# A change to a kernel

A Trainium2 kernel in raw Bass. Each change is traced through the code before it is run; then its result is given, and at the end why.

## The inputs

From the reference program:

~~~python
D_MODEL = 1024
BATCH = 1
SEQ = 256
DEPTH = 2
DEC_BATCH = 8
DEC_SEQ = 8
PAST_LEN = 1024
PAGE_SIZE = 128
N_META = 16
EPS = 1e-6
POOL_WINDOWS = (2, 4, 8, 16)
N_POOL_GROUPS = len(POOL_WINDOWS)
POOL_GROUP = D_MODEL // N_POOL_GROUPS
POOL_BUF = max(POOL_WINDOWS) - 1
N_HEADS = 16
Q_LORA = 384
KV_LORA = 256
QK_NOPE = 64
QK_ROPE = 32
V_HEAD = 64
ROPE_BASE = 10000.0
Q_BLOCK = 128
ATTN_SCALE = (QK_NOPE + QK_ROPE) ** -0.5
D_FF = 2816
N_EXPERTS = 8
TOP_K = 2
N_POOL_LAYERS = (DEPTH + 1) // 2
N_ATTN_LAYERS = DEPTH // 2
kernel_name = 'hybrid_pool_mla_moe_step'
~~~

The reference program's inputs, by name, type and shape:

~~~text
x_prompt: float32 [1, 256, 1024]
x_sample: float32 [8, 8, 1024]
cache_ckv: float32 [1, 81, 128, 256]
cache_kpe: float32 [1, 81, 128, 32]
state_pool: float32 [1, 8, 15, 1024]
page_table: int32 [8, 8]
meta_tokens: float32 [16, 1024]
g_mix: float32 [2, 1024]
g_ffn: float32 [2, 1024]
g_final: float32 [1024]
pool_w: float32 [1, 4, 256, 256]
pool_scale: float32 [1, 1024]
mla_w_in: float32 [1, 1024, 672]
mla_g_q: float32 [1, 384]
mla_g_kv: float32 [1, 256]
mla_w_uq: float32 [1, 384, 1536]
mla_w_uk: float32 [1, 256, 16, 64]
mla_w_uv: float32 [1, 256, 16, 64]
mla_w_o: float32 [1, 1024, 1024]
ffn_w_gate: float32 [1, 1024, 2816]
ffn_w_up: float32 [1, 1024, 2816]
ffn_w_down: float32 [1, 2816, 1024]
moe_w_router: float32 [1, 1024, 8]
moe_b_router: float32 [1, 8]
moe_w_gate: float32 [1, 8, 1024, 2816]
moe_w_up: float32 [1, 8, 1024, 2816]
moe_w_down: float32 [1, 8, 2816, 1024]
~~~

## The kernel

This version passes the check below. Parts that the changes do not touch are left out, as marked.

~~~python
from contextlib import ExitStack
import numpy as np
import concourse.bass as bass
from concourse import mybir
F32 = mybir.dt.float32
F32R = mybir.dt.float32r
BF16 = mybir.dt.bfloat16
I32 = mybir.dt.int32
ALU = mybir.AluOpType
ACT = mybir.ActivationFunctionType
AX = mybir.AxisListType
P = 128
D = 1024
KD = D // P
SEQ, META, NB, NS = 256, 16, 8, 8
SMP = NB * NS
TP = SEQ + META
T = SMP + TP
NT = 3
TT = T // NT
# ... lines 21 to 25 left out
QL, KL, NOPE, ROPE, VH = 384, 256, 64, 32, 64
HALF = ROPE // 2
QH = NOPE + ROPE
KV = KL + ROPE
PROJ = QL + KL + ROPE
# ... lines 31 to 37 left out
MAXI = 2 * T // CAP + NE
NEG = -1e30
LOW = -3e38
CW = 256
NC = FF // CW
UNIT = KD * CW
# ... lines 44 to 50 left out
CHUNKS = ((0, 1024), (1024, 1024), (2048, 768))
# ... lines 52 to 68 left out
GU1, DN0, GU2, DN1, GU0, DN2 = (ITER.index(u[0]) for u in (gate_up_units(1), down_units(0), gate_up_units(2), down_units(1),
# ... lines 70 to 72 left out
def landed(i, last=False):
    order = LAST if last else ITER
    slot = (NF + i) % RING
    every = sum(transfers(u) for k, u in enumerate(ITER) if (NF + k) % RING == slot)
    here = sum(transfers(u) for k, u in enumerate(order[:i + 1]) if (NF + k) % RING == slot)
# ... lines 78 to 83 left out
PAIR_DONE = {AU.index(("head", 2 * p + 1)): p for p in range(H // 2)}
_W = [("ident", 128), ("upper", TT), ("iota", 128), ("part", 1), ("mask", 2 * P), ("maskt", TP), ("maskd", NS),
      ("cos", NT * HALF), ("sin", NT * HALF), ("ridx", NE), ("tri", NE * NE), ("steps", NE * NT), ("slots", MAXI + 2), ("tokens", NT)]
_WP = [("pm0", 4 * P), ("plow", 4 * BUF2), ("pm1", 4 * P), ("pstate", 4 * SMP)]
COL, NCOL, NPOOL = {}, 0, 0
for _k, _w in _W:
    COL[_k] = (NCOL, NCOL + _w)
    NCOL += _w
for _k, _w in _WP:
# ... lines 93 to 98 stand in the diff
        (pooling if name[0] == "p" and name != "part" else c)[:a.shape[0], COL[name][0]:COL[name][1]] = a.reshape(a.shape[0], -1)
    put("ident", np.eye(P))
    put("upper", np.triu(np.ones((TT, TT)), 1))
    put("iota", np.tile(np.arange(P), (P, 1)))
    put("part", np.arange(P)[:, None] - (CAP - 1))
# ... lines 104 to 125 left out
    for g, w in enumerate(WINDOWS):
# ... lines 127 to 141 left out
def program(nc, a, o):
    ctx = ExitStack()
    top = [16640]
    def place(name, shape, dtype, off=None):
        n = 4 * int(np.prod(shape[1:]))
        if off is None:
            off = top[0]
            top[0] += (n + 31) // 32 * 32
        return nc.alloc_sbuf_tensor_at(name, shape, dtype, offset=off)
    X = place("X", [TT, NT, D], F32)
    H_OFF = top[0]
    HN = place("HN", [TT, NT, D], F32)
    HT_OFF = top[0]
    HTH = place("HTH", [P, KD, T], F32R)
    CN = place("CN", [P, NCOL], F32)
    SCR_OFF = top[0]
    SCR = place("SCR", [P, D], F32)
    G_OFF = top[0]
    G = [place(f"G{i}", [TT, D], F32) for i in range(3)]
    GQ_OFF = top[0]
    GQ = place("GQ", [TT, QL], F32)
# ... lines 163 to 169 stand in the diff
    PAGES = place("PAGES", [1, NB * NPG], I32)
    WR = place("WR", [P, KD, NE], F32)
    BR = place("BR", [TT, NE], F32)
    NHALF = place("NHALF", [TT, 2], F32)
    A = top[0]
# ... lines 175 to 195 left out
    HTL = get("HTL", [P, KD, T], F32R)
    SG = get("SG", [P, T])
    AF = get("AF", [P, T])
    AH = get("AH", [P, 2, T], F32R)
    AL = get("AL", [P, 2, T], F32R)
    get = area()
    get.cur[0] = FFN_END
    DTL = get("DTL", [P, KD, T], F32R)
# ... lines 204 to 206 left out
    PW = get("PW", [P, KD, 256])
    PWL = place("PWL", [P, KD, 256], F32R, get.cur[0] - 8 * D)
    CPF = get("CPF", [P, NPOOL])
    PWH = place("PWH", [P, KD, 256], F32R, A + 9 * 4 * UNIT)
# ... lines 211 to 213 left out
    DTH = place("DTH", [P, KD, T], F32R, HT_OFF)
    PSC = place("PSC", [P, D], F32, G_OFF + 4 * D)
# ... lines 216 to 231 left out
    QTR = get("QTR", [QH, H, T])
# ... lines 233 to 237 left out
    QLL = [place(f"QLL{c}", [P, NB, H * NS], F32R, off) for c, off in enumerate((SCR_OFF, S7 + 4 * NPG * KC))]
# ... lines 239 to 299 left out
    GC = get("GC", [P, 1], F32)
# ... lines 301 to 310 left out
    HND = nc.dram_tensor("tokens_normed", (1 + T, D), F32, kind="Internal").ap()
    XD = nc.dram_tensor("tokens_added", (CAP + T, D), F32, kind="Internal").ap()
    PS = ctx.enter_context(nc.psum_tensor("PS", [P, 8, 512], F32))
    def sem(name):
        return ctx.enter_context(nc.semaphore(name))
    def cn(name, rows=P):
        return (CP if name in dict(_WP) else CN)[0:rows, COL[name][0]:COL[name][1]]
    ident = cn("ident")
    x_in = [sem(f"x_in{t}") for t in range(NT)]
# ... lines 320 to 322 left out
    gain0_in, pool_in, pool_w_in = sem("gain0_in"), sem("pool_in"), sem("pool_w_in")
# ... lines 324 to 327 left out
    win_in, wuq_in, wuk_in, wuv_in, wo_in = (sem(n) for n in ("win_in", "wuq_in", "wuk_in", "wuv_in", "wo_in"))
    cache_in = [sem(f"cache_in{i}") for i in range(3)]
    knew_in = sem("knew_in")
    squares, normed = sem("squares"), sem("normed")
    turned = {i: sem(f"turned{i}") for i in (1, 2, 3)}
    turned_act = {i: sem(f"turned_act{i}") for i in (1, 2, 3)}
    turned_dve = {i: sem(f"turned_dve{i}") for i in (1, 2, 3)}
    pool_mm, pool_act, pool_dve, pool_y, pool_out = (sem(n) for n in ("pool_mm", "pool_act", "pool_dve", "pool_y", "pool_out"))
    pool_high, pool_low, pool_w_high, pool_w_scaled = (sem(n) for n in ("pool_high", "pool_low", "pool_w_high", "pool_w_scaled"))
    pool_c_in, pool_table = sem("pool_c_in"), sem("pool_table")
    x_pooled, x_dense, x_mixed, x_added = (sem(n) for n in ("x_pooled", "x_dense", "x_mixed", "x_added"))
    gate_mm, silu_done, act_made, act_high, act_low = (
        sem(n) for n in ("gate_mm", "silu_done", "act_made", "act_high", "act_low"))
    stored, y_out = sem("stored"), sem("y_out")
    dve_step = sem("dve_step")
    act_step = sem("act_step")
    inverse_root, inverse_root_qk = sem("inverse_root"), sem("inverse_root_qk")
    pool_step = sem("pool_step")
# ... lines 346 to 361 left out
        sem(n) for n in ("k_mm", "k_ev", "kpe_copied", "v_mm", "v_ev", "uk_t", "uk_ev", "ql_mm", "ql_ev"))
    s_mm, s_nm, s_exp, s_norm, s_pt, s_ptc, s_o, s_oc = (
        sem(n) for n in ("s_mm", "s_nm", "s_exp", "s_norm", "s_pt", "s_ptc", "s_o", "s_oc"))
    d_ct, d_cte_act, d_cte_dve, d_s, d_nm, d_exp, d_pt, d_ptc_act, d_ptc_dve, d_o, d_ol, d_olt, d_olc = (
        sem(n) for n in ("d_ct", "d_cte_act", "d_cte_dve", "d_s", "d_nm", "d_exp", "d_pt", "d_ptc_act",
                         "d_ptc_dve", "d_o", "d_ol", "d_olt", "d_olc"))
# ... lines 368 to 370 left out
        sem(n) for n in ("r_mm", "r_cnt_mm", "r_dve", "r_act", "items_known"))
    i_idx, i_ix, i_iy, i_xn, i_xt, i_xh, i_xl, i_sg, i_a, i_t, i_ath, i_atl, i_y, y_stored = (
        sem(n) for n in ("i_idx", "i_ix", "i_iy", "i_xn", "i_xt", "i_xh", "i_xl", "i_sg", "i_a", "i_t", "i_ath", "i_atl", "i_y", "y_stored"))
# ... lines 374 to 376 left out
    def load_dense(sp, c, slot):
        cols = slice(c * CW, (c + 1) * CW)
        if c >= RING_D:
            sp.wait_ge(unit_used, 3 * (c - RING_D) + 2)
        for g, w in enumerate(("ffn_w_gate", "ffn_w_up")):
            sp.dma_start(PAIR[slot][:, :, g, :], a[w][0, :, cols].rearrange("(k p) f -> p k f", p=P)).then_inc(gu_in[slot], 16)
        if c >= RING_D:
            sp.wait_ge(unit_used, 3 * (c - RING_D) + 3)
        sp.dma_start(RAW[3 * slot + 2][:, :].rearrange("p (j d) -> p j d", d=D),
                     a["ffn_w_down"][0, cols, :].rearrange("(j p) d -> p j d", p=P)).then_inc(dn_in[slot], 16)
# ... lines 387 to 405 left out
    def dense_high(u):
        return UH[2][:, :] if u == 2 else UH[u][:, :].rearrange("p (k g f) -> p k g f", g=2, f=P)
    @block.sync
    def _(sp):
        sp.dma_start(X[0:SMP, 0, :], a["x_sample"].rearrange("b s d -> (b s) d")).then_inc(x_in[0], 16)
# ... lines 411 to 420 stand in the diff
        sp.dma_start(CN[:, 0:P], a["consts"][:, 0:P]).then_inc(consts_in, 16)
        sp.dma_start(G[2][:, :], a["g_ffn"][0:1, :].partition_broadcast(TT)).then_inc(gains_in, 16)
        for c in range(RING_D):
            load_dense(sp, c, c)
        sp.dma_start(CN[:, P:NCOL], a["consts"][:, P:NCOL]).then_inc(small_in, 16)
# ... lines 426 to 487 left out
        for t in range(NT):
            sp.wait_ge(unit_used, NU * (before_last + 1) + NF + GU2)
            sp.dma_start(X[:, t, :], XD[CAP + t * TT:CAP + (t + 1) * TT, :]).then_inc(x_back, 16)
        sp.wait_ge(normed, 4 * NT + 1)
        sp.dma_start(o["y_sample"].rearrange("b s d -> (b s) d"), HN[0:SMP, 0, :]).then_inc(y_out, 16)
        sp.dma_start(o["y_prompt"][0, 0:TT - SMP - META, :], HN[SMP + META:TT, 0, :]).then_inc(y_out, 16)
        for t in (1, 2):
            r = t * TT - SMP - META
# ... lines 496 to 499 left out
    def _(pool):
        count = [0]
        def store(dst, src):
            count[0] += 16
# ... lines 504 to 507 left out
        def inverse_roots(i, step, width, done):
            cols = slice(i, i + step * (width - 1) + 1, step)
            steps[0] += 1
            nc.gpsimd.tensor_scalar(RS[:, cols], SS[:, cols], EPS, None, ALU.add).then_inc(pool_step, 1)
            pool.wait_ge(pool_step, steps[0])
            nc.gpsimd.tensor_tensor(RS[:, cols], RS[:, cols], NHALF[:, 0:width], ALU.pow).then_inc(done, 1)
        def roots_of(n):
            for t in range(NT):
                pool.wait_ge(squares, NT * n + t + 1)
# ... lines 517 to 529 stand in the diff
        roots_of(1)
        roots_of(2)
        for t in range(NT):
            pool.wait_ge(sq_q, 2 * t + 2)
            inverse_roots(15 + t, 3, 2, inverse_root_qk)
        pool.wait_ge(latent_ready, NT)
# ... lines 536 to 544 left out
        for h in range(H):
            nc.gpsimd.tensor_copy(KT[NOPE:QH, h, :], KPT[NOPE:QH, SMP:T]).then_inc(kpe_copied, 1)
        for b in range(NB):
            pool.wait_ge(kpe_copied, H + b)
            pool.wait_ge(cache_in[b % 3], 16 * 2 * NPG * (b // 3 + 1))
            nc.gpsimd.tensor_copy(CC[b % 3][:, :, KL + ROPE:KC].rearrange("p n (i r) -> p n i r", i=2),
                                  CC[b % 3][:, :, KL:KL + ROPE].unsqueeze(2).to_broadcast([P, NPG, 2, ROPE])).then_inc(kpe_copied, 1)
        for i, t in enumerate(MIXED):
            pool.wait_ge(squares, 3 * NT + i + 1)
            inverse_roots(9 + t, 1, 1, inverse_root)
            if i:
                for k in ((0, 1) if i == 1 else (2,)):
# ... lines 557 to 559 left out
                    pool.dma_start(XD[CAP + t * TT:CAP + (t + 1) * TT, :], X[:, t, :]).then_inc(y_stored, 16)
# ... lines 561 to 588 left out
        roots_of(4)
        pool.wait_ge(stored, count[0])
        pool.wait_ge(pool_out, 16 * 2)
    @block.scalar
    def _(act):
        link = linker(act, act_step)
        def split_high(dst, src, n, loaded, count):
            act.wait_ge(loaded, count)
            if not (isinstance(n, int) and n < HIGH):
                act.wait_ge(unit_used, n - HIGH + 1)
            nc.scalar.copy(dst, src).then_inc(unit_high, 1)
        def square(n, t, ready, count, before=None, junk=SCR):
            act.wait_ge(ready, count)
            before = t if before is None else before
            if before:
                act.wait_ge(squares, NT * n + before)
            nc.scalar.activation(junk[0:TT, :], X[:, t, :], ACT.Square, scale=1 / 32,
                                 accum_out=SS[:, 3 * n + t:3 * n + t + 1]).then_inc(squares, 1)
        def tile_high(n, t):
            for g in range(2):
                act.wait_ge(turned[n], 2 * t + g + 1)
                nc.scalar.copy(HTH[:, 4 * g:4 * g + 4, t * TT:(t + 1) * TT],
                               PS[:, g, 0:4 * TT].rearrange("p (d t) -> p d t", d=4)).then_inc(turned_act[n], 1)
        def tokens_split(t):
            act.wait_ge(normed, t + 1)
            nc.scalar.copy(HNH[:, t, :], HN[:, t, :]).then_inc(pool_high, 1)
        def pooled(d):
            act.wait_ge(pool_mm, d + 1)
# ... lines 617 to 623 stand in the diff
        square(0, 2, x_in[2], 16)
        tokens_split(1)
        tokens_split(2)
        act.wait_ge(pool_in, 16)
        nc.scalar.copy(STH[:, :], ST[:, :]).then_inc(pool_high, 1)
# ... lines 629 to 643 left out
        def dense_step(c, q, fills, last):
            nxt = (c + 1) % RING_D
            for j in range(2):
                tile = 2 * q + j
                act.wait_ge(gate_mm, tile + 1)
                nc.scalar.activation(SG[:, :], PS[:, 0, 0:T], ACT.Silu).then_inc(silu_done, 1)
                act.wait_ge(act_made, tile + 1)
                nc.scalar.copy(AH[:, j, :], AF[:, :]).then_inc(act_high, 1)
                if last and j == 0:
                    act.wait_ge(win_in, 16)
                    for k in range(KD):
                        nc.scalar.copy(WINH[k][:, :], WIN[:, k, :]).then_inc(wide_high, 1)
# ... lines 656 to 664 left out
        def tile_out(i):
            act.wait_ge(turned[3], 2 * i + 1)
            nc.scalar.copy(HT3[:, i % 2, 0:4, :], PS[:, 0, 0:4 * TT].rearrange("p (d t) -> p d t", d=4))\
              .then_inc(turned_act[3], 1)
        def projected(t):
            act.wait_ge(proj_mm, 2 * t + 1)
            link(nc.scalar.copy(PR[:, t, 0:512], PS[0:TT, 2 + 2 * t, :]))
            act.wait_ge(proj_mm, 2 * t + 2)
            nc.scalar.copy(PR[:, t, 512:PROJ], PS[0:TT, 3 + 2 * t, 0:PROJ - 512]).then_inc(proj_out, 1)
            act.wait_ge(proj_out, t + 1)
            act.wait_ge(sq_q, 2 * t) if t else act.wait_ge(squares, 2 * NT + NT)
            nc.scalar.activation(SCR[0:TT, 0:QL], PR[:, t, 0:QL], ACT.Square, scale=float(QL) ** -0.5,
                                 accum_out=SS[:, 15 + t:16 + t]).then_inc(sq_q, 1)
            act.wait_ge(sq_q, 2 * t + 1)
            nc.scalar.activation(SCR[0:TT, 0:KL], PR[:, t, QL:QL + KL], ACT.Square, scale=1 / 16,
                                 accum_out=SS[:, 18 + t:19 + t]).then_inc(sq_q, 1)
        def latent_high(t):
            act.wait_ge(lat_t, 2 * t + 1)
            nc.scalar.copy(CQTH[:, :, t * TT:(t + 1) * TT], PS[:, 0, 0:3 * TT].rearrange("p (n t) -> p n t", n=3))\
# ... lines 684 to 691 left out
        def query_weights_high(k):
            nc.scalar.copy(WUQH[:, k, :], WUQ[:, k, :]).then_inc(wide_high, 1)
# ... lines 694 to 701 left out
        for t in range(NT):
            for i in range(2):
                act.wait_ge(q_mm, 3 * t + i + 1)
                nc.scalar.copy(Q[:, t, i * 512:(i + 1) * 512], PS[0:TT, q_bank(t, i), :]).then_inc(q_ev, 1)
            if t == 0:
                latent_high(2)
        for h in range(H):
            act.wait_ge(k_mm, h // 2 + 1)
            nc.scalar.copy(KT[0:NOPE, h, :], PS[h % 2 * NOPE:h % 2 * NOPE + NOPE, key_bank(h // 2), 0:TP]).then_inc(k_ev, 1)
        for h in range(H):
            for c in range(2):
                n = 2 * h + c
                if n % 4 == 3:
                    act.wait_ge(uk_t, n + 1)
                    src = PS[0:NOPE, 2 + n // 4 % 4, :].rearrange("p (i x) -> p i x", i=2)
                    nc.scalar.copy(UKT[:, h - 1:h + 1, :], src).then_inc(uk_ev, 4)
        for h in range(1, H, 2):
            act.wait_ge(qt_t, h + 1)
            nc.scalar.copy(QTR[:, h, :], PS[0:QH, h % 8, 0:T]).then_inc(qt_act, 1)
# ... lines 721 to 724 left out
        def cache_out(b, g):
            act.wait_ge(d_ct, 6 * b + g + 1)
            rows = P if g < 4 else 3 * ROPE
            nc.scalar.copy(keys_turned(CTH, CTR, b, g), PS[0:rows, turn_bank("cache", b, g), :]).then_inc(d_cte_act, 1)
# ... lines 729 to 738 left out
        for i in range(2):
            nc.scalar.copy(QPS[i * ROPE:(i + 1) * ROPE, :, :], QPS[2 * ROPE:3 * ROPE, :, :].bitcast(F32)).then_inc(operand_high, 1)
        act.wait_ge(lat_e, 9)
        nc.scalar.copy(NKH[:, :, :], CKT[:, :, 0:SMP]).then_inc(operand_high, 1)
        for i in (0, 2):
            nc.scalar.copy(NKR[i * ROPE:(i + 1) * ROPE, :], KPT[NOPE:QH, 0:SMP]).then_inc(operand_high, 1)
        for g in range(6):
            cache_out(0, g)
        for u in range(NAU + 2):
# ... lines 748 to 754 left out
            if u >= 2:
                w = u - 2
                act.wait_ge(s_pt, w + 1)
                if AU[w][0] == "head":
                    nc.scalar.copy(PPT[w % 2][:, :], PS[:, 3 + w % 2, 0:384]).then_inc(s_ptc, 2)
                else:
                    nc.scalar.copy(PPT[w % 2][:, 0:256], PS[:, 3 + w % 2, 0:256]).then_inc(s_ptc, 1)
                    nc.scalar.copy(PPT[w % 2][0:16, 256:384], PS[0:16, 3 + w % 2, 256:384]).then_inc(s_ptc, 1)
        for b in range(NB):
# ... lines 764 to 774 left out
            nc.scalar.copy(PDT[:, 0:4, :].rearrange("p a q -> p (a q)"), PS[:, turn_bank("probs", b, 0), :]).then_inc(d_ptc_act, 1)
# ... lines 776 to 783 left out
        for g in range(2):
            act.wait_ge(do_mm, g + 1)
            nc.scalar.copy(OT[:, 4 * g:4 * g + 4, 0:SMP], PS[:, g, 0:4 * SMP].rearrange("p (k t) -> p k t", k=4)).then_inc(do_ev, 1)
# ... lines 787 to 799 left out
        def tokens_high(m):
            for g in range(2):
                act.wait_ge(i_xt, 2 * m + g + 1)
                nc.scalar.copy(XH[:, 4 * g:4 * g + 4, :].rearrange("p k c -> p (k c)"), PS[:, 6 + g, :]).then_inc(i_xh, 1)
        def gate(c, used):
            act.wait_ge(unit_used, used)
            width = CHUNKS[c][1]
            nc.scalar.activation(EG[:, 0:width], PS[:, 0:2, :].rearrange("p b n -> p (b n)")[:, 0:width], ACT.Silu).then_inc(i_sg, 1)
        def hidden_high(c, j):
            for g in range(2):
                n = 4 if c < 2 or g == 0 else 2
                act.wait_ge(i_t, 6 * j + 2 * c + g + 1)
                nc.scalar.copy(ATH[:, 4 * g:4 * g + n, :].rearrange("p k c -> p (k c)"), PS[:, 6 + g, 0:n * P]).then_inc(i_ath, 1)
# ... lines 813 to 816 left out
        nc.scalar.copy(YS[:, 0:2], RPS[0][:, 0:2]).then_inc(i_y, 2)
# ... lines 818 to 821 left out
        def item(j, last):
            order = LAST if last else ITER
            for i in range(len(order)):
# ... lines 825 to 828 left out
                elif not last:
# ... lines 830 to 832 left out
                elif i == DN0 - 2:
                    gate(1, NU * (j + 1) + NF + DN0 - 1)
                elif i == GU2 - 1:
                    hidden_high(1, j)
                elif i == DN1 - 2:
                    gate(2, NU * (j + 1) + NF + DN1 - 1)
                elif i == DN1 - 1 and not last:
                    tokens_high(j + 1)
                elif i == (GU0 - 2 if last else GU0 - 1):
                    hidden_high(2, j)
                elif i == DN2 - 2 and not last:
# ... lines 844 to 847 left out
            for h in range(2):
                if h == 0 or last:
                    act.wait_ge(back_half, h + 1) if last else act.wait_ge(unit_used, NU * (j + 1) + NF + len(order))
                nc.scalar.activation((YH if last else YS)[:, h * 512:(h + 1) * 512], PS[:, 4 + h, :], ACT.Copy,
                                     scale=GC[:, 0:1]).then_inc(i_y, 1)
# ... lines 853 to 860 left out
    def _(dve):
        link = linker(dve, dve_step)
        V_ = nc.vector
        link(V_.memset(ZB[:, :], 0.0))
        def norm(n, gain, tiles=range(NT)):
            for t in tiles:
                i = 3 * n + t
                dve.wait_ge(inverse_root, NT * n + t + 1)
                V_.scalar_tensor_tensor(out=HN[:, t, :], in0=X[:, t, :], scalar=RS[:, i:i + 1], in1=gain,
                                        op0=ALU.mult, op1=ALU.mult).then_inc(normed, 1)
# ... lines 871 to 874 left out
        def split_low(dst, src, high, n):
            dve.wait_ge(unit_high, n + 1)
            V_.tensor_tensor(dst, src, high.bitcast(F32), ALU.subtract).then_inc(unit_low, 1)
        def tile_low(n, t):
            for g in range(2):
                dve.wait_ge(turned_act[n], 2 * t + g + 1)
                where = (slice(None), slice(4 * g, 4 * g + 4), slice(t * TT, (t + 1) * TT))
                V_.tensor_tensor(HTL[where], PS[:, g, 0:4 * TT].rearrange("p (d t) -> p d t", d=4),
                                 HTH[where].bitcast(F32), ALU.subtract).then_inc(turned_dve[n], 1)
        dve.wait_ge(gain0_in, 16)
        def tokens_split(t):
            dve.wait_ge(pool_high, t + 1)
            V_.tensor_tensor(HNL[:, t, :], HN[:, t, :], HNH[:, t, :].bitcast(F32), ALU.subtract).then_inc(pool_low, 1)
        def pooled(d):
            dve.wait_ge(pool_act, d + 1)
# ... lines 890 to 906 stand in the diff
            pool_weights(d // 4)
        def first_low(u):
# ... lines 909 to 923 stand in the diff
        norm(1, G[2][:, :], (0,))
        add_pooled(2)
        norm(1, G[2][:, :], (1,))
        tile_low(1, 0)
        norm(1, G[2][:, :], (2,))
        tile_low(1, 1)
        tile_low(1, 2)
        first_low(1)
        first_low(2)
        def dense_step(c, q, last):
            nxt = (c + 1) % RING_D
            for j in range(2):
# ... lines 936 to 942 left out
                V_.tensor_tensor(AF[:, :], SG[:, :], PS[:, 1, 0:T], ALU.mult).then_inc(act_made, 1)
                dve.wait_ge(act_high, tile + 1)
                V_.tensor_tensor(AL[:, j, :], AF[:, :], AH[:, j, :].bitcast(F32), ALU.subtract).then_inc(act_low, 1)
                if last and j == 0:
                    for k in range(KD):
                        dve.wait_ge(wide_high, k + 1)
                        V_.tensor_tensor(WINL[:, k, :], WIN[:, k, :], WINH[k][:, :].bitcast(F32), ALU.subtract)\
# ... lines 950 to 959 left out
        def dense_in(t):
            dve.wait_ge(dense_done, t + 1) if t < NT - 1 else dve.wait_ge(unit_used, NU)
            for half in range(2):
                cols = slice(half * 512, half * 512 + 512)
                ins = V_.tensor_tensor(X[:, t, cols], X[:, t, cols], PS[0:TT, 2 + 2 * t + half, :], ALU.add)
                if half == 0:
# ... lines 966 to 970 left out
        def latent(t):
            dve.wait_ge(inverse_root_qk, t + 1)
            dve.wait_ge(proj_out, t + 1)
            V_.scalar_tensor_tensor(out=PR[:, t, 0:QL], in0=PR[:, t, 0:QL], scalar=RS[:, 15 + t:16 + t],
                                    in1=GQ[:, :], op0=ALU.mult, op1=ALU.mult)
            V_.scalar_tensor_tensor(out=KVN[:, t, 0:KL], in0=PR[:, t, QL:QL + KL], scalar=RS[:, 18 + t:19 + t],
                                    in1=GKV[:, :], op0=ALU.mult, op1=ALU.mult)
            x1, x2 = PR[:, t, QL + KL:QL + KL + HALF], PR[:, t, QL + KL + HALF:PROJ]
            V_.tensor_tensor(KR[:, 0, :], x1, cos[:, t, :], ALU.mult)
            V_.tensor_tensor(KR[:, 1, :], x2, sin[:, t, :], ALU.mult)
            V_.tensor_tensor(KR[:, 2, :], x2, cos[:, t, :], ALU.mult)
            link(V_.tensor_tensor(KR[:, 3, :], x1, sin[:, t, :], ALU.mult))
            link(V_.tensor_tensor(KVN[:, t, KL:KL + HALF], KR[:, 0, :], KR[:, 1, :], ALU.subtract))
            V_.tensor_tensor(KVN[:, t, KL + HALF:KV], KR[:, 2, :], KR[:, 3, :], ALU.add).then_inc(latent_ready, 1)
            dve.wait_ge(latent_ready, t + 1)
        def latent_out(t):
            cols = slice(t * TT, (t + 1) * TT)
            dve.wait_ge(lat_h, t + 1)
            V_.tensor_tensor(CQTL[:, :, cols], PS[:, 0, 0:3 * TT].rearrange("p (n t) -> p n t", n=3),
                             CQTH[:, :, cols].bitcast(F32), ALU.subtract).then_inc(lat_e, 1)
            dve.wait_ge(lat_t, 2 * t + 2)
            V_.tensor_copy(CKT[:, :, cols], PS[:, 1, 0:2 * TT].rearrange("p (n t) -> p n t", n=2)).then_inc(lat_e, 1)
            V_.tensor_copy(KPT[NOPE:QH, cols], PS[NOPE:QH, 1, 2 * TT:3 * TT]).then_inc(lat_e, 1)
# ... lines 994 to 1002 left out
        def query_weights_low(k):
            dve.wait_ge(wide_high, KD + k + 1)
            V_.tensor_tensor(WUQL[:, k, :], WUQ[:, k, :], WUQH[:, k, :].bitcast(F32), ALU.subtract).then_inc(wide_low, 1)
# ... lines 1006 to 1030 left out
        for h in range(0, H, 2):
            dve.wait_ge(qt_t, h + 1)
            V_.tensor_copy(QTR[:, h, :], PS[0:QH, h % 8, 0:T]).then_inc(qt_dve, 1)
        for i, (p0, rows) in enumerate(KB):
            for half in range(2):
                n = 2 * i + half
                dve.wait_ge(v_mm, n + 1)
                V_.tensor_copy(V[0:rows, i, half * 512:(half + 1) * 512], PS[0:rows, half, :]).then_inc(v_ev, 1)
        dve.wait_ge(qt_dve, H // 2)
        dve.wait_ge(qt_act, H // 2)
        for n in range(4):
# ... lines 1042 to 1045 left out
            V_.tensor_tensor(QLL[c][:, :, :].rearrange("p b (h s) -> p h b s", h=H)[:, 8 * g:8 * g + 8],
                             PS[:, 2 + n, :].rearrange("p (h b s) -> p h b s", h=8, b=NB),
                             QLH[:, c, :, :].rearrange("p b (h s) -> p h b s", h=H)[:, 8 * g:8 * g + 8].bitcast(F32),
                             ALU.subtract).then_inc(ql_ev, 1)
        dve.wait_ge(operand_high, 7)
        high = QPS[2 * ROPE:3 * ROPE, :, :].rearrange("p b (h s) -> p h b s", h=H)
        V_.tensor_tensor(high, QTR[NOPE:QH, :, 0:SMP].rearrange("p h (b s) -> p h b s", b=NB), high.bitcast(F32),
                         ALU.subtract).then_inc(ql_ev, 1)
        dve.wait_ge(operand_high, 10)
        V_.tensor_tensor(NKL[:, :, :], CKT[:, :, 0:SMP], NKH[:, :, :].bitcast(F32), ALU.subtract).then_inc(ql_ev, 1)
        V_.tensor_tensor(NKR[ROPE:2 * ROPE, :], KPT[NOPE:QH, 0:SMP], NKR[2 * ROPE:3 * ROPE, :].bitcast(F32),
                         ALU.subtract).then_inc(ql_ev, 1)
        def cache_out(b, g):
            dve.wait_ge(d_cte_act, 6 * b + g + 1)
            rows = slice(0, P) if g < 4 else slice(ROPE, 2 * ROPE)
            V_.tensor_tensor(keys_turned(CTL, CTR, b, g)[rows, :], PS[rows, turn_bank("cache", b, g), :], keys_turned(CTH, CTR, b, g)[rows, :].bitcast(F32),
                             ALU.subtract).then_inc(d_cte_dve, 1)
        for g in range(6):
            cache_out(0, g)
        for u in range(NAU + 4):
            if u < NAU:
# ... lines 1067 to 1074 left out
                V_.tensor_scalar(st[:, 2:2 + len(parts)], st[:, 0:len(parts)], -SCALE, None, ALU.mult).then_inc(s_nm, 1)
# ... lines 1076 to 1084 left out
            if u - 4 in PAIR_DONE:
                p = PAIR_DONE[u - 4]
                dve.wait_ge(s_o, u - 3)
                V_.tensor_copy(OT[:, p, SMP:T], PS[:, 5 + p % 3, 0:TP]).then_inc(s_oc, 1)
        def mix_in(i):
            t, half = MIXED[i // 2], i % 2
            cols = slice(half * 512, half * 512 + 512)
            dve.wait_ge(wo_mm, i + 1)
            V_.tensor_tensor(X[:, t, cols], X[:, t, cols], PS[0:TT, mix_bank(i), :], ALU.add).then_inc(x_mixed, 1)
        def latent_output(b):
            dve.wait_ge(d_o, b + 1)
            V_.tensor_scalar(OL[:, :], PS[:, 7, 0:KL], DS[:, 7:8], None, ALU.mult).then_inc(d_ol, 1)
        for b in range(NB):
# ... lines 1098 to 1103 left out
            V_.tensor_scalar(DS[:, 3:4], DS[:, 2:3], -SCALE, None, ALU.mult).then_inc(d_nm, 1)
# ... lines 1105 to 1121 left out
        def norm_mixed(i):
            t = MIXED[i]
            dve.wait_ge(inverse_root, 3 * NT + i + 1)
            V_.scalar_tensor_tensor(out=HN[:, t, :], in0=X[:, t, :], scalar=RS[:, 9 + t:10 + t], in1=G[2][:, :],
                                    op0=ALU.mult, op1=ALU.mult).then_inc(normed, 1)
# ... lines 1127 to 1164 left out
        link(V_.scalar_tensor_tensor(out=rt(4), in0=rt(2), scalar=LOW, in1=rt(1), op0=ALU.mult, op1=ALU.add))
# ... lines 1166 to 1180 left out
        link(V_.scalar_tensor_tensor(out=rt(9), in0=TO[0:TT, 2:3, :].to_broadcast([TT, NT, NE]), scalar=float(CAP),
                                     in1=PS[0:TT, 3, 0:NT * NE].rearrange("p (t e) -> p t e", t=NT), op0=ALU.mult, op1=ALU.add))
# ... lines 1183 to 1187 left out
        link(V_.scalar_tensor_tensor(out=SB[:, 1, :], in0=SB[:, 0, :], scalar=-float(CAP), in1=pos, op0=ALU.mult, op1=ALU.add))
# ... lines 1189 to 1197 left out
        def tokens_low(m):
            for g in range(2):
                dve.wait_ge(i_xh, 2 * m + g + 1)
                V_.tensor_tensor(XL[:, 4 * g:4 * g + 4, :].rearrange("p k c -> p (k c)"), PS[:, 6 + g, :],
                                 XH[:, 4 * g:4 * g + 4, :].rearrange("p k c -> p (k c)").bitcast(F32),
                                 ALU.subtract).then_inc(i_xl, 1)
        def hidden(c, n, used):
            dve.wait_ge(i_sg, n)
            dve.wait_ge(unit_used, used)
            width = CHUNKS[c][1]
            V_.tensor_tensor(EA[:, 0:width], EG[:, 0:width], PS[:, 2:4, :].rearrange("p b n -> p (b n)")[:, 0:width],
                             ALU.mult).then_inc(i_a, 1)
        def hidden_low(c, j):
            for g in range(2):
                n = 4 if c < 2 or g == 0 else 2
                dve.wait_ge(i_ath, 6 * j + 2 * c + g + 1)
                V_.tensor_tensor(ATL[:, 4 * g:4 * g + n, :].rearrange("p k c -> p (k c)"), PS[:, 6 + g, 0:n * P],
                                 ATH[:, 4 * g:4 * g + n, :].rearrange("p k c -> p (k c)").bitcast(F32), ALU.subtract).then_inc(i_atl, 1)
# ... lines 1216 to 1226 left out
        V_.tensor_tensor(RC[:, 4:6, :], RC[:, 10:12, :], RC[:, 0:1, :].to_broadcast([TT, 2, NT]), ALU.subtract).then_inc(r_dve, 1)
# ... lines 1228 to 1234 left out
        for v, part in enumerate((GH[:, :, :].bitcast(F32), GF[:, :, :])):
            ins = V_.tensor_tensor(MG[:, v, :, :], OA[:, :, :], part.rearrange("p i t -> p (i t)").unsqueeze(2)
                                   .to_broadcast([TT, 2 * NT, MAXI + 1]), ALU.mult)
# ... lines 1238 to 1244 left out
        link(V_.tensor_scalar(IS0[:, :], IDX[:, 0:MAXI], 0.0, cn("part"), ALU.is_equal, ALU.mult))
        V_.scalar_tensor_tensor(out=IDS[:, :], in0=IDX[:, 0:MAXI], scalar=float(CAP - 1), in1=IS0[:, :], op0=ALU.add, op1=ALU.add)\
          .then_inc(i_idx, 1)
        def item(j, last):
            order = LAST if last else ITER
            for i in range(len(order)):
                if i == DN0 - 1:
                    hidden(1, 3 * j + 2, NU * (j + 1) + NF + DN0)
                elif i == DN1 - 1:
                    hidden(2, 3 * j + 3, NU * (j + 1) + NF + DN1)
                elif i == DN2 - 1 and not last:
# ... lines 1256 to 1260 left out
                elif i == GU2 - 1:
                    hidden_low(1, j)
                elif i == DN1 - 1 and not last:
                    tokens_low(j + 1)
                elif i == (GU0 - 2 if last else GU0 - 1):
# ... lines 1266 to 1276 left out
        for h in range(2):
            dve.wait_ge(i_y, 2 * before_last + 3 + h)
            cols = slice(h * 512, h * 512 + 512)
            V_.scalar_tensor_tensor(out=YL[:, cols], in0=PS[:, 4 + h, :], scalar=GC[:, 0:1], in1=YH[:, cols].bitcast(F32),
                                    op0=ALU.mult, op1=ALU.subtract).then_inc(back_ready, 1)
        dve.wait_ge(later_gain_in, 48)
        def add_rows(t):
            dve.wait_ge(x_back, 16 * NT)
            dve.wait_ge(back_mm, t + 1)
            V_.tensor_tensor(X[:, t, :], X[:, t, :], PS[0:TT, back_bank(t):back_bank(t) + 2, :].rearrange("p b n -> p (b n)"),
# ... lines 1287 to 1293 left out
    def _(pe):
        mm = nc.tensor.matmul
        def turn_tile(n, t, before=None):
# ... lines 1297 to 1301 left out
            for d in range(KD):
                ins = nc.tensor.transpose(PS[:, d // 4, d % 4 * TT:(d % 4 + 1) * TT], HN[:, t, d * P:(d + 1) * P],
                                          ident[0:TT, 0:TT])
                if d % 4 == 3:
                    ins.then_inc(turned[n], 1)
        def three(out, wh, wl, xh, xl, start, stop):
# ... lines 1308 to 1316 stand in the diff
        def pool_tile(t, d, part):
            wide = P if t < NT - 1 else TT
            return mm(PS[:, d, t * TT:t * TT + wide], part[:, t, d * P:(d + 1) * P], pm[min(t, 1)][:, d // 2, 0:wide],
                      start=False, stop=False, skip_group_check=True)
        for t in range(NT - 1):
            pe.wait_ge(pool_table, t + 1)
            pe.wait_ge(pool_high, t + 1)
            for d in range(KD):
                pool_tile(t, d, HNH)
                if t == 0:
                    mm(PS[:, d, SMP:SMP + BUF2], HNH[:, 0, d * P:(d + 1) * P], lows[:, d // 2, :], start=False, stop=False,
                       skip_group_check=True)
# ... lines 1329 to 1334 stand in the diff
        pe.wait_ge(pool_table, 3)
        pe.wait_ge(pool_high, NT + 1)
        for d in range(KD):
            mm(PS[:, d, 0:SMP], STH[:, d * P:(d + 1) * P], state[:, d // 2, :], start=False, stop=False, skip_group_check=True)
        pe.wait_ge(pool_low, NT + 1)
        for d in range(KD):
# ... lines 1341 to 1363 stand in the diff
                wh, wl = dense_high(j), dense_low(c, j)
                pe.wait_ge(unit_low, 3 * q + j + 1)
                for g in range(2):
                    if j:
                        pe.wait_ge(silu_done if g == 0 else act_made, 2 * q + 1)
                    for k in range(KD):
                        ins = three(PS[:, g, 0:T], wh[:, k, g, :], wl[:, k, g, :], HTH[:, k, :], HTL[:, k, :],
# ... lines 1371 to 1376 left out
            for t, j in [(t, j) for t in range(NT) for j in range(2)] if last else [(t, j) for j in range(2) for t in range(NT)]:
                if not last and t == 0:
                    pe.wait_ge(act_low, 2 * q + j + 1)
                for n in range(2):
                    cols = slice(j * D + n * 512, j * D + n * 512 + 512)
                    ins = three(PS[0:TT, 2 + 2 * t + n, :], AH[:, j, t * TT:(t + 1) * TT],
                                AL[:, j, t * TT:(t + 1) * TT], wh[:, cols], wl[:, cols], False, False)
# ... lines 1384 to 1391 left out
        def project_in(t, block):
            if block == 0:
                pe.wait_ge(turned_dve[2], 2 * t + 2)
            cols = slice(t * TT, (t + 1) * TT)
            lo, hi = ((0, 512), (512, PROJ))[block]
            for k in range(KD):
                ins = three(PS[0:TT, 2 + 2 * t + block, 0:hi - lo], HTH[:, k, cols], HTL[:, k, cols],
                            WINH[k][:, lo:hi], WINL[:, k, lo:hi], k == 0, k == KD - 1)
            ins.then_inc(proj_mm, 1)
        def turn_latent(t):
# ... lines 1402 to 1404 left out
            for n in range(6):
                rows = QH if n == 5 else P
                src = PR[:, t, n * P:(n + 1) * P] if n < 3 else KVN[:, t, (n - 3) * P:(n - 2) * P] if n < 5 \
                    else KVN[:, t, KV - QH:KV]
                ins = nc.tensor.transpose(PS[0:rows, n // 3, n % 3 * TT:(n % 3 + 1) * TT], src, ident[0:TT, 0:TT])
                if n % 3 == 2:
                    ins.then_inc(lat_t, 1)
        def queries(t, i):
# ... lines 1413 to 1416 left out
            cols, out = slice(t * TT, (t + 1) * TT), slice(i * 512, (i + 1) * 512)
            for k in range(3):
                ins = three(PS[0:TT, q_bank(t, i), :], CQTH[:, k, cols], CQTL[:, k, cols], WUQH[:, k, out],
# ... lines 1420 to 1470 left out
        for i, (p0, rows) in enumerate(KB):
# ... lines 1472 to 1499 left out
        def turn_cache(b, g):
            part, half = g // 2, g % 2
# ... lines 1502 to 1505 left out
            rows = 3 * ROPE if part == 2 else P
# ... lines 1507 to 1561 left out
        def project_out(i, k):
            t, half = MIXED[i // 2], i % 2
# ... lines 1564 to 1581 left out
        for b in range(NB):
# ... lines 1583 to 1585 left out
            for n in range(3):
                width = 512 if n < 2 else NS
# ... lines 1588 to 1629 left out
            mm(PS[:, 7, 0:KL], PDT[0:NS, NPG, :], KNEW[:, b, :], start=False, stop=True).then_inc(d_o, 1)
# ... lines 1631 to 1633 left out
        for h in range(H):
            lo = h % 2 * VH
            for c in range(2):
                ins = mm(PS[lo:lo + VH, h // 8, (h // 2 % 4) * SMP:(h // 2 % 4 + 1) * SMP],
                         WUV[:, c, h * VH:(h + 1) * VH], OLT[:, c, h, :], start=(c == 0), stop=(c == 1),
                         skip_group_check=True)
# ... lines 1640 to 1710 left out
        for v in range(2):
            for n in range(2 * NT):
                ins = mm(PS[:, 5, 0:MAXI + 1], OB[:, n, :], MG[:, v, n, :], start=(v == 0 and n == 0), stop=(v == 1 and n == 2 * NT - 1),
                         skip_group_check=True)
# ... lines 1715 to 1717 left out
        def item(j, last):
# ... lines 1719 to 1741 left out
            for h in range(2):
                for i in range(2):
                    cols = slice((2 * i + h) * 512, (2 * i + h + 1) * 512)
# ... lines 1745 to 1751 left out
        for t in range(NT):
            for h in range(2):
                if t == 0:
                    pe.wait_ge(back_ready, 1 + NT + h + 1)
                cols = slice(h * 512, h * 512 + 512)
# ... lines 1757 to 1766 left out
def keys_turned(latent, rotary, b, g):
    cols = slice(g % 2 * 512, g % 2 * 512 + 512)
# ... lines 1769 to 1778 left out
MIXED = (1, 2, 0)
# ... lines 1780 to 1802 left out
~~~

## The check

Each version is built for the chip and then run in the instruction-level simulator with its race detector on. The run must end, and the outputs must be finite and agree with the reference within bounds. A version can fail by a data race, a semaphore race, a deadlock, NaN or inf, wrong values, a read of memory that it has not written, or a refusal by the build. The simulator fills memory that was never written with NaN and refuses most reads of bytes that still belong to an earlier tile. The race detector takes semaphore waits and drains, with what follows from them, as order. Queue order serves between TensorE's matmuls and transposes, except in the row-tile case below; on another engine it does not order a compute instruction's write after an earlier compute instruction's read, whatever the distance. It also counts as data races, when nothing orders them, two engines on one PSUM bank and 32-partition quadrant, reads included; two matmuls from different row tiles of one tiling mode into one bank and quadrant; and two Pool instructions in which different Q7 cores both read or both write the same 16 partitions, the cores being counted from each operand's start partition. A wait on an engine's compute instruction covers its earlier compute instructions. Most reads of SBUF or PSUM bytes last written under another tensor's name are refused, padding included.

## Change 1, to the kernel above

~~~diff
--- before.py
+++ after.py
@@ -93,6 +93,7 @@
     COL[_k] = (NPOOL, NPOOL + _w)
     NPOOL += _w
 POOL_PARTS = ((0, COL["plow"][1]), (COL["pm1"][0], COL["pm1"][1]), (COL["pstate"][0], NPOOL))
+POOL_ORDER = [(0, 0), (1, 0), (0, 1), (1, 1), (2, 0), (2, 1)]
 def shape_constants():
     c, pooling = np.zeros((P, NCOL), np.float32), np.zeros((P, NPOOL), np.float32)
     def put(name, a):
@@ -163,7 +164,7 @@
     GKV = place("GKV", [TT, KL], F32)
     SS = place("SS", [TT, 32], F32)
     RS = place("RS", [TT, 32], F32)
-    ZB = place("ZB", [1, 512], BF16)
+    ZB = place("ZB", [P, 512], BF16)
     RPS = [place(f"RPS{i}", [P, 8], F32) for i in range(4)]
     DS = place("DS", [P, 8], F32)
     DM = place("DM", [P, NS], F32)
@@ -411,10 +412,11 @@
         sp.dma_start(X[SMP:SMP + META, 0, :], a["meta_tokens"]).then_inc(x_in[0], 16)
         sp.dma_start(X[SMP + META:TT, 0, :], a["x_prompt"][0, 0:TT - SMP - META, :]).then_inc(x_in[0], 16)
         sp.dma_start(G[0][:, :], a["g_mix"][0:1, :].partition_broadcast(TT)).then_inc(gain0_in, 16)
-        for t in (1, 2):
-            r = t * TT - SMP - META
-            sp.dma_start(X[:, t, :], a["x_prompt"][0, r:r + TT, :]).then_inc(x_in[t], 16)
-        sp.dma_start(CPF[:, :], a["consts_pool"]).then_inc(pool_c_in, 16)
+        for t, (lo, hi) in enumerate(POOL_PARTS):
+            if t:
+                r = t * TT - SMP - META
+                sp.dma_start(X[:, t, :], a["x_prompt"][0, r:r + TT, :]).then_inc(x_in[t], 16)
+            sp.dma_start(CPF[:, lo:hi], a["consts_pool"][:, lo:hi]).then_inc(pool_c_in, 16)
         sp.dma_start(ST[:, :], a["state_pool"][0].rearrange("b n d -> (b n) d")).then_inc(pool_in, 16)
         sp.dma_start(PSC[:, :], a["pool_scale"][0:1, :].partition_broadcast(P)).then_inc(pool_w_in, 16)
         sp.dma_start(PW[:, :, :], a["pool_w"][0].rearrange("g (c p) n -> p (g c) n", p=P)).then_inc(pool_w_in, 16)
@@ -517,13 +519,18 @@
                 inverse_roots(3 * n + t, 1, 1, inverse_root)
         pool.dma_start(o["pool_sample"][0, :, 0:BUF - NS, :], a["state_pool"][0, :, NS:BUF, :]).then_inc(stored, 16)
         count[0] += 16
-        roots_of(0)
-        pool.wait_ge(inverse_root, NT)
-        pool.wait_ge(pool_c_in, 16)
-        for i, (lo, hi) in enumerate(POOL_PARTS):
-            if i:
-                pool.wait_ge(pool_table, i)
+        for t, (lo, hi) in enumerate(POOL_PARTS):
+            pool.wait_ge(squares, t + 1)
+            inverse_roots(t, 1, 1, inverse_root)
+            pool.wait_ge(inverse_root, t + 1)
+            pool.wait_ge(pool_c_in, 16 * (t + 1))
             nc.gpsimd.tensor_copy(CP[:, lo:hi], CPF[:, lo:hi]).then_inc(pool_table, 1)
+        pool.wait_ge(pool_w_in, 16 * 2)
+        for half in range(2):
+            weights = PW[:, 4 * half:4 * half + 4, :].rearrange("p (g c) n -> p g c n", c=2)
+            scale = PSC[:, half * 512:half * 512 + 512].rearrange("p (g n) -> p g n", g=2)
+            nc.gpsimd.tensor_tensor(weights, weights, scale.unsqueeze(2).to_broadcast([P, 2, 2, 256]), ALU.mult)\
+              .then_inc(pool_w_scaled, 1)
         pool.wait_ge(normed, NT)
         pool.dma_start(o["pool_prompt"][0, 0], HN[TT - BUF:TT, 2, :]).then_inc(pool_out, 16)
         pool.dma_start(o["pool_sample"][0, :, BUF - NS:BUF, :], HN[0:SMP, 0, :]).then_inc(pool_out, 16)
@@ -617,7 +624,7 @@
             nc.scalar.copy(DTH[:, d, :], PS[:, d, 0:T]).then_inc(pool_act, 1)
         def pool_weights(c):
             act.wait_ge(pool_w_scaled, c + 1)
-            nc.scalar.copy(PWH[:, c:KD:2, :], PW[:, c:KD:2, :]).then_inc(pool_w_high, 1)
+            nc.scalar.copy(PWH[:, 4 * c:4 * c + 4, :], PW[:, 4 * c:4 * c + 4, :]).then_inc(pool_w_high, 1)
         square(0, 0, x_in[0], 16 * 3)
         square(0, 1, x_in[1], 16)
         tokens_split(0)
@@ -890,17 +897,13 @@
             V_.tensor_tensor(DTL[:, d, :], PS[:, d, 0:T], DTH[:, d, :].bitcast(F32), ALU.subtract).then_inc(pool_dve, 1)
         def pool_weights(c):
             dve.wait_ge(pool_w_high, c + 1)
-            V_.tensor_tensor(PWL[:, c:KD:2, :], PW[:, c:KD:2, :], PWH[:, c:KD:2, :].bitcast(F32), ALU.subtract)\
-              .then_inc(pool_dve, 1)
+            part = (slice(None), slice(4 * c, 4 * c + 4), slice(None))
+            V_.tensor_tensor(PWL[part], PW[part], PWH[part].bitcast(F32), ALU.subtract).then_inc(pool_dve, 1)
         for t in range(NT):
             norm(0, G[0][:, :], (t,))
             tokens_split(t)
         dve.wait_ge(pool_high, NT + 1)
         V_.tensor_tensor(STL[:, :], ST[:, :], STH[:, :].bitcast(F32), ALU.subtract).then_inc(pool_low, 1)
-        dve.wait_ge(pool_w_in, 16 * 2)
-        for c in range(2):
-            half = PW[:, c:KD:2, :]
-            V_.tensor_tensor(half, half, PSC[:, :].rearrange("p (g n) -> p g n", g=4), ALU.mult).then_inc(pool_w_scaled, 1)
         for d in range(0, KD, 4):
             for i in range(4):
                 pooled(d + i)
@@ -909,15 +912,15 @@
             split_low(dense_low(0, u), dense_raw(0, u), dense_high(u), u)
         def add_pooled(t):
             for half in range(2):
-                dve.wait_ge(pool_y, 2 * t + half + 1)
+                dve.wait_ge(pool_y, POOL_ORDER.index((t, half)) + 1)
                 cols = slice(half * 512, half * 512 + 512)
                 ins = V_.tensor_tensor(X[:, t, cols], X[:, t, cols], PS[0:TT, 2 * t + half, :], ALU.add)
                 if half == 0:
                     link(ins)
             ins.then_inc(x_pooled, 1)
             dve.wait_ge(x_pooled, t + 1)
+        first_low(0)
         add_pooled(0)
-        first_low(0)
         add_pooled(1)
         dve.wait_ge(gains_in, 16)
         dve.wait_ge(pool_out, 16 * 2)
@@ -1308,9 +1311,13 @@
             mm(out, wh, xh, start=start, stop=False, skip_group_check=True)
             mm(out, wh, xl, start=False, stop=False, skip_group_check=True)
             return mm(out, wl, xh, start=False, stop=stop, skip_group_check=True)
+        def add_zeros(bank, rows, width, count):
+            for i in range(count):
+                mm(PS[0:rows, bank, 0:width], ZB[:, 0:rows], ZB[:, 0:width], start=False, stop=False, skip_group_check=True)
         pe.wait_ge(dve_step, 1)
         for d in range(KD):
-            mm(PS[:, d, 0:T], ZB[0:1, 0:P], ZB[0:1, 0:T], start=True, stop=False, skip_group_check=True)
+            mm(PS[:, d, 0:T], ZB[:, 0:P], ZB[:, 0:T], start=True, stop=False, skip_group_check=True)
+        add_zeros(0, P, T, 32)
         pm = [cn("pm0", TT).rearrange("p (g t) -> p g t", g=4), cn("pm1", TT).rearrange("p (g t) -> p g t", g=4)]
         state = cn("pstate", NB * BUF).rearrange("p (g t) -> p g t", g=4)
         lows = cn("plow", TT).rearrange("p (g t) -> p g t", g=4)
@@ -1329,6 +1336,7 @@
             pe.wait_ge(pool_low, t + 1)
             for d in range(KD):
                 pool_tile(t, d, HNL)
+            add_zeros(0, P, T, 8)
         pe.wait_ge(pool_high, NT)
         for d in range(KD):
             pool_tile(NT - 1, d, HNH)
@@ -1341,23 +1349,27 @@
             pool_tile(NT - 1, d, HNL)
             mm(PS[:, d, 0:SMP], STL[:, d * P:(d + 1) * P], state[:, d // 2, :], start=False, stop=True,
                skip_group_check=True).then_inc(pool_mm, 1)
-        pe.wait_ge(pool_dve, KD + 2)
-        for t in range(NT):
+        for n, (t, half) in enumerate(POOL_ORDER):
+            if n == 0:
+                pe.wait_ge(pool_dve, 5)
+            elif n == 2:
+                pe.wait_ge(pool_dve, KD + 2)
             cols = slice(t * TT, (t + 1) * TT)
-            for half in range(2):
-                for g in (2 * half, 2 * half + 1):
-                    for c in range(2):
-                        n = 2 * g + c
-                        ins = three(PS[0:TT, 2 * t + half, g % 2 * 256:(g % 2 + 1) * 256], DTH[:, n, cols], DTL[:, n, cols],
-                                    PWH[:, n, :], PWL[:, n, :], c == 0, c == 1)
-                ins.then_inc(pool_y, 1)
+            for g in (2 * half, 2 * half + 1):
+                for c in range(2):
+                    d = 2 * g + c
+                    ins = three(PS[0:TT, 2 * t + half, g % 2 * 256:(g % 2 + 1) * 256], DTH[:, d, cols], DTL[:, d, cols],
+                                PWH[:, d, :], PWL[:, d, :], c == 0, c == 1)
+            ins.then_inc(pool_y, 1)
         pe.wait_ge(consts_in, 16)
         turn_tile(1, 0)
         pe.wait_ge(x_pooled, NT)
         for t in (1, 2):
             for i in range(3):
-                mm(PS[0:TT, 3 * t - 1 + i, :], ZB[0:1, 0:TT], ZB[0:1, 0:512], start=True, stop=False, skip_group_check=True)
+                mm(PS[0:TT, 3 * t - 1 + i, :], ZB[:, 0:TT], ZB[:, 0:512], start=True, stop=False, skip_group_check=True)
+            add_zeros(3 * t, TT, 512, 5)
             turn_tile(1, t)
+        add_zeros(2, TT, 512, 5)
         pe.wait_ge(turned_dve[1], 2 * NT)
         def dense_step(c, q, last=False):
             for j in range(2):
~~~

### Trace

1. The hunks in order.
 - `POOL_ORDER` is a new list of six (tile, half) pairs.
 - `ZB` grows from 1 to `P` partitions.
 - The one `CPF` load becomes three loads over `POOL_PARTS`, interleaved with the X loads, all incrementing `pool_c_in`.
 - Pool: roots, table copies and `pool_c_in` waits go per tile. The weight scaling moves here from DVE (`PW`, `PSC`, `pool_w_scaled`).
 - ACT and DVE `pool_weights` use slices `4c:4c+4`. DVE loses its scaling, `add_pooled` waits by `POOL_ORDER.index`, and `first_low(0)` moves ahead of `add_pooled(0)`.
 - PE gains `add_zeros` on banks 0, 3, 6 and 2, zero matmuls with 128 rows, and pooled projections in the new order behind `pool_dve` 5 and then `KD + 2`.

2. `ZB`. `place` counts 4*512 = 2048 bytes per partition whatever shape[0] is, so nothing moves. `link(V_.memset(ZB[:, :], 0.0))` writes all 128 rows, and PE has `pe.wait_ge(dve_step, 1)` before the first use. The bytes are written, as bf16 zeros, before they are read.

3. The split load. SP issues `sp.dma_start(CPF[:, lo:hi], a["consts_pool"][:, lo:hi]).then_inc(pool_c_in, 16)` for t = 0, 1, 2. Between them stand only the X loads, with no SP wait. All three loads can therefore be in flight, and `pool_c_in` collects 48 in total. Coverage: the parts run from 0 to the end of plow, then pm1, then pstate to `NPOOL`. These are contiguous, so every column is loaded.

4. The waits on it. Pool executes `pool.wait_ge(pool_c_in, 16 * (t + 1))`, that is 16, 32, 48, each before `tensor_copy(CP[:, lo:hi], CPF[:, lo:hi])`. Question: does 16 mean that part 0 has landed? The DMA page of the Trainium skill says that a DMA's 16 increments come from engines that finish independently, and that a wait for 16·(k+1) can pass before DMA k has landed when a later DMA shares the semaphore. It asks for one semaphore per in-flight slot.
 At t = 0 the value 16 can be formed from, say, 10 increments of part 0 and 6 of part 1. At t = 1, 32 can be formed with part 2's help. Only 48 is unambiguous.

5. Does something else order these three DMAs? Pool first waits `squares` t + 1, which hangs on `x_in[t]`. X tile 1 is issued after CPF part 0, but on another semaphore, and the same page says completion is not FIFO per issuing engine. So `x_in[1]` reaching 16 is no help at t = 0: there Pool has waited only for what hangs on `x_in[0]`, whose loads are issued before part 0. No SP wait separates the loads either.
 By contrast, the printed waits around `x_in[0]` (16 * 3), `pool_w_in` (16 * 2) and `x_back` (16 * NT) all ask for the whole sum in flight. The old `pool_c_in` had one load and one wait of 16. This is a wait that different increments can meet: the finding.

6. Pool roots and copies. `inverse_roots(t, 1, 1, inverse_root)` touches column t of `RS` and `SS`, the same columns as `roots_of(0)`; the total stays NT. The removed `pool.wait_ge(pool_table, i)`: does copy t still precede copy t+1? Between them the next `inverse_roots` waits `pool_step` on an add queued after copy t, and a wait on an engine's compute instruction covers its earlier compute instructions. Order is kept.
 For cycles: `squares` 3 needs ACT past `tokens_split(0)`, hence `normed` 1, hence `inverse_root` 1, which Pool gives at t = 0. There is no cycle.

7. Scaling on Pool. `PW` index is 2g + c. Half 0 takes indices 0..3 (g = 0, 1) and PSC columns 0..511; half 1 takes 4..7 and 512..1023. The broadcast `[P, 2, 2, 256]` gives each g its own 256 scales for both c. SBUF fp32 multiply is within Pool's reach, all operands start at partition 0, so each core works on its own partitions. It waits `pool_w_in` 32, the full sum of two loads. The halves are disjoint in `PW`, so the second does not disturb ACT's read of the first.

8. `pool_weights`. ACT waits `pool_w_scaled` c + 1, DVE waits `pool_w_high` c + 1. `PWL` lies 8*D = 8192 bytes back from the cursor, which is exactly on `PW`; the subtract is in place element by element. While Pool scales indices 4..7, DVE writes 0..3, so bytes stay apart.

9. The projection order. DVE emits pooled 0..3, weights 0, pooled 4..7, weights 1: `pool_dve` 5 means d 0..3 and half 0 are ready. n = 0 writes bank 0 and n = 1 bank 2, both using d 0..3. Banks 0 and 2 have been read by ACT (through `pool_act`) and DVE by then. n = 2 waits 10, so banks 1, 3, 4, 5 are drained. DVE's waits become 1, 3 for tile 0, 2, 4 for tile 1, and 5, 6 for tile 2, matching `POOL_ORDER`.

10. `first_low(0)` first. It waits `unit_high` 1 to 3 depending on the unit list. Would ACT need `x_pooled` before it gives unit 0? The ACT lines that decide this, 629 to 643, are left out, so this remains an open risk rather than a finding.

11. `add_zeros`. The early calls add zeros to bank 0, before any `pool_mm`, so only PE touches it. The late ones touch banks 3, 6 and 2 after `x_pooled` NT and after their `start=True` zeros; later dense groups accumulate on them with start False. Values are unchanged, and only TensorE uses those banks until the dense sums end. The contraction uses 128 rows, no partial row tile.

12. Weighing. The arithmetic and PSUM order hold. `pool_c_in` shared by three unordered loads with partial waits is a fault on every schedule, since it follows from the program's order and not from timing. It comes early in the kernel, at the first Pool table copy. The unread CPF bytes behind it would be a data race as a consequence, but the ambiguous wait is the direct form. A deadlock at `first_low(0)` is only possible. The forecast is a semaphore race on `pool_c_in`.

Verdict before the run: it fails with a semaphore race (chance of passing: 12 in 100).

### Result

The version failed with a semaphore race.

~~~text
SemaphoreRace: Pool (I-1256) waits for semaphore $160 pool_c_in >= 16, which can be met by SP (I-226) (incremented it to 16) and also by SP (I-230) (incremented it to 48): on hardware the wait may pass after either.
~~~

## Trying a fix

Steps 3 to 5 of the trace found this fault. Pool's `pool_c_in >= 16` is the wait at t = 0; SP (I-226) is the load of part 0, and SP (I-230), which reaches 48, likely that of part 2. A repair must order each later part's increments after the earlier part's; an SP wait does so without new semaphores.

~~~diff
--- before.py
+++ after.py
@@ -417,4 +417,5 @@
                 r = t * TT - SMP - META
                 sp.dma_start(X[:, t, :], a["x_prompt"][0, r:r + TT, :]).then_inc(x_in[t], 16)
+                sp.wait_ge(pool_c_in, 16 * t)
             sp.dma_start(CPF[:, lo:hi], a["consts_pool"][:, lo:hi]).then_inc(pool_c_in, 16)
         sp.dma_start(ST[:, :], a["state_pool"][0].rearrange("b n d -> (b n) d")).then_inc(pool_in, 16)
~~~

SP now issues part 1 only after 16 and part 2 only after 32, so each increment that a Pool wait does not count follows those it counts. The waits hang on loads already issued, so SP cannot block itself, and the totals stay 16, 32 and 48. The three parts and the copies per tile remain. The risk left is a fault hidden so far, above all the earlier `first_low(0)`, whose ACT side is in left-out lines. Chance of passing: 80 in 100.

The patched version passed the check.

The run confirms that ordered issue ends the semaphore race and that no hidden fault follows in the check; the patched version was not run on a chip. Ordering the loads was not the only possible repair, although the try says that a repair must do so: a semaphore for each part would also cure the fault. The patch cures the fault with more order than needed: it gives up the overlap of the three `CPF` loads and holds back all that SP issues after each wait. The three parts and the copies per tile stay. No other printed place needs the same mending.

## Why change 1 failed

The DMA page of the Trainium skill decides it: a DMA's increments come from engines that finish independently, so a later load in flight can fill a partial count. Before change 1 a single load raised `pool_c_in` to 16, and the wait asked for all of it. A chip could be harmed as well: the page reports stale reads on trn2 from this pattern, and here Pool could copy tables that have not landed. No chip run of this kernel is shown.

The trace in hindsight. The trace's forecast was right. Steps 4 and 5 decided it: the shared count, then the absence of any SP wait or completion order that could rescue it.

Step 10 has a false sentence. Step 10 says "It waits `unit_high` 1 to 3 depending on the unit list". `first_low(u)` passes u as n to `split_low`, which waits `unit_high` n + 1, so `first_low(0)` waits for exactly 1.

Step 10's doubt about a deadlock rested on left-out ACT lines. The patched version keeps `first_low(0)` ahead of `add_pooled(0)`, so the check met no hang there. It also keeps the scaling on Pool, the new projection order and the zero matmuls, which agrees with steps 7 to 9 and 11.

To carry over. When one load is split into several on the same semaphore, compare each wait with the total that all loads in flight can add. A wait below that total is safe only where every increment that it does not count is ordered after the wait, or after the increments that it counts. An issuer's wait for the earlier loads' full count, placed before the later load, gives that order; a semaphore per load makes it unnecessary.
